# A change to a kernel

A Trainium2 kernel in raw Bass. Each change is traced through the code before it is run; then its result is given, and at the end why.

## The inputs

From the reference program:

~~~python
D_MODEL = 1024
BATCH = 1
SEQ = 512
DEPTH = 1
HEAD_DIM = 64
N_ATTN_HEADS = 8
N_HGRN_HEADS = 8
ATTN_WIDTH = N_ATTN_HEADS * HEAD_DIM
HGRN_WIDTH = N_HGRN_HEADS * HEAD_DIM
MIX_WIDTH = ATTN_WIDTH + HGRN_WIDTH
IN_PROJ_WIDTH = 3 * ATTN_WIDTH + 4 * HGRN_WIDTH
DILATED_CONFIGS = ((128, 1), (512, 4), (2048, 16))
ATTN_BLOCK = 128
HGRN_CHUNK = 32
N_GROUPS = 4
EXPERTS_PER_GROUP = 8
N_EXPERTS = N_GROUPS * EXPERTS_PER_GROUP
EXPERT_TOP_K = 2
D_EXPERT = 512
MOE_BLOCK = 128
EPS = 1e-6
DEPTH_2 = 2
GRID_W = 64
CTX_LEN = 256
N_EVEN = (DEPTH_2 + 1) // 2
N_ODD = DEPTH_2 // 2
D_FF = 4 * D_MODEL
N_MOD = 6
F32 = jnp.float32
MLA_HEADS = 8
MLA_NOPE = 64
MLA_ROPE = 32
MLA_V = 64
MLA_QK = MLA_NOPE + MLA_ROPE
MLA_Q_RANK = 3 * D_MODEL // 8
MLA_KV_RANK = D_MODEL // 4
ROPE_THETA = 10000.0
Q_BLOCK = 128
GLA_HEADS = 4
GLA_DK = 64
GLA_DV = 128
GLA_GATE_RANK = 16
GLA_GATE_NORM = 16.0
GLA_CHUNK = 64
GDN_HEADS = 8
GDN_DK = 64
GDN_DV = 128
GDN_CONV = 3
GDN_CHUNK = 64
def setup_inputs(seed=0):
    out = dict(first_inputs(seed))
    for name, value in second_inputs(seed + 1).items():
        if name != "x":
            out[name + "_2"] = value
    return out
def setup_inputs(seed=0):
    import zlib
    import numpy as np
    out = dict(_drawn_inputs(seed))
    spreads = {}
    factors = {'b_group': 4.838,
     'b_router': 4.939,
     'norm1_w_2': 2.678,
     'mla_q_norm_2': 8.0,
     'mla_w_uq_2': 3.189,
     'mla_kv_norm_2': 8.0,
     'gla_gate_bias_2': 8.0,
     'gla_o_norm_2': 7.632,
     'gdn_o_norm_2': 27.261,
     'norm2_w_2': 5.972}
    for name, (base, spread) in spreads.items():
        noise = np.random.default_rng([zlib.crc32(name.encode()), seed]).standard_normal(out[name].shape)
        drawn = base * np.exp(spread * noise) if base else spread * noise
        out[name] = jnp.asarray(drawn.astype(out[name].dtype))
    for name, factor in factors.items():
        out[name] = (out[name] * factor).astype(out[name].dtype)
    return out
~~~

## The kernel

This version passes the check below. Parts that the changes do not touch are left out, as marked.

~~~python
from contextlib import ExitStack
import numpy as np
import concourse.bass as bass
from concourse import mybir
class Parts:
    pass
P = 128
D = 1024
KT = D // P
S = 512
CTX = 256
TT = S + CTX
# ... lines 13 to 15 left out
FP = mybir.dt.float32
# ... lines 17 to 50 left out
    mult = ((dist >= 0) & (dist <= 128)) * 1.0 + ((dist >= 0) & (dist % 4 == 0)) + ((dist >= 0) & (dist % 16 == 0))
# ... lines 52 to 84 left out
def setup(nc, ctx, d):
    E = Parts()
    E.nc, E.d = nc, d
    E.ps = ctx.enter_context(nc.psum_tensor("ps", [P, 8 * BANK], FP))
    E.bank = lambda b, w=BANK, p=P: E.ps[0:p, b * BANK:b * BANK + w]
    E.hT = ctx.enter_context(nc.sbuf_tensor("hT", [P, KT, TT], FP))
    E.aT = ctx.enter_context(nc.sbuf_tensor("aT", [P, KT, TT], FP))
    E.vcol = ctx.enter_context(nc.sbuf_tensor("vcol", [P, 256], FP))
    E.base = ctx.enter_context(nc.sbuf_tensor("base", [P, 3 * P + 32], FP))
    E.ident, E.ones, E.blk64 = (E.base[:, i * P:(i + 1) * P] for i in range(3))
    E.fold = E.base[:, 3 * P:3 * P + 32]
    E.mod = ctx.enter_context(nc.sbuf_tensor("mod", [P, 2, 6 * KT, 2], FP))
    E.nw = ctx.enter_context(nc.sbuf_tensor("norm_weights", [P, 2, 2, KT, 2], FP))
    E.v = lambda name, i: E.vcol[:, VEC_AT[name] + i:VEC_AT[name] + i + 1]
    def sem(name):
        return nc.alloc_semaphore(name=name)
# ... lines 101 to 115 stand in the diff
            def _(sp):
                sp.dma_start(E.base[:], d["cst"][:, 0:3 * P + 32]).then_inc(base_in, 16)
                for t in range(4):
# ... lines 119 to 126 stand in the diff
                for u in range(8):
                    t, half = u // 2, u % 2
                    if half == 0:
                        pe.wait_ge(x_in[t], 16)
                    if u >= 6:
                        pe.wait_ge(x_dve if half else x_act, 1)
                    for i in range(4):
                        k = 4 * half + i
                        last = pe.transpose(E.bank(u % 6)[:, i * P:(i + 1) * P], xr[:, t, k * P:(k + 1) * P], E.ident)
                    last.then_inc(x_turned, 1)
                pe.wait_ge(vec_in, 32)
                for i in range(2):
                    last = pe.transpose(E.bank(7)[:, i * P:i * P + rows[i]], vrow[0:rows[i], i, :], E.ident[0:rows[i], 0:rows[i]])
                last.then_inc(vec_turned, 1)
# ... lines 141 to 153 stand in the diff
                for t in range(4):
                    act.wait_ge(x_in[t], 16)
                    act.activation(sq[:, t, :], xr[:, t, :], ACT.Square, accum_out=total[:, t:t + 1]).then_inc(squared, 1)
                    act.wait_ge(x_turned, 2 * t + 1)
                    act.activation(E.hT[:, 0:4, t * P:(t + 1) * P], E.bank(2 * t % 6).rearrange("p (k n) -> p k n", k=4), ACT.Copy).then_inc(x_act, 1)
                act.wait_ge(squared, 4)
# ... lines 160 to 168 stand in the diff
                    dve.wait_ge(x_turned, 2 * t + 2)
                    dve.tensor_copy(E.hT[:, 4:8, t * P:(t + 1) * P], E.bank((2 * t + 1) % 6).rearrange("p (k n) -> p k n", k=4)).then_inc(x_dve, 1)
                dve.wait_ge(base_in, 16)
                dve.wait_ge(rooted, 2)
                for t in range(4):
                    dve.tensor_scalar(diag[:, t, :], E.ident, rstd[:, t:t + 1], None, ALU.mult).then_inc(diagonal, 1)
                dve.wait_ge(vec_turned, 1)
                dve.tensor_copy(E.vcol[:, 0:N_VEC], E.bank(7, N_VEC))
def ring_of(E, c, name, ws, slots=2, at_once=True, room=None, early=0):
# ... lines 178 to 180 left out
    G.slots, G.ring = slots, c.enter_context(E.nc.sbuf_tensor(f"{name}_ring", [P, slots, width], FP)) if room is None else room
# ... lines 182 to 196 left out
class Squares:
    def __init__(self, E, name, T):
        self.E, self.T = E, T
        self.squared, self.added = E.sem(f"{name}_squared"), E.sem(f"{name}_squares_added")
# ... lines 201 to 206 left out
    def square(self, act, n):
        if n >= 2:
            act.wait_ge(self.added, max(1, n - 2))
        act.activation(self.square_of(self.E, n, self.T), self.E.hT[:, n, 0:self.T], ACT.Square).then_inc(self.squared, 1)
# ... lines 211 to 218 left out
class Normed:
    def __init__(self, E, c, name, T, scale, shift):
        sb = lambda n: c.enter_context(E.nc.sbuf_tensor(f"{name}_{n}", [P, KT, T], mybir.dt.float32r))
        self.E, self.T, self.scale, self.shift = E, T, scale, shift
        self.segs = [(0, S)] + ([(S, T)] if T > S else [])
        self.high, self.low = sb("x_high"), sb("x_low")
        self.summed, self.rooted, self.scaled, self.x_high, self.x_low = (E.sem(f"{name}_{x}") for x in (
            "summed", "rooted", "scaled", "x_high", "x_low"))
    def sums(self, pe):
        E = self.E
# ... lines 229 to 232 left out
    def root(self, act):
        E, rstd = self.E, Squares.sum_of(self.E, self.T)
        act.preload_act_table_set("natural_log_exp_and_others")
        act.wait_ge(self.summed, 1)
        act.activation(rstd, E.ps[:, 6 * BANK:6 * BANK + self.T], ACT.Ln, scale=1.0 / D, bias=EPS).then_inc(self.rooted, 1)
        act.wait_ge(self.rooted, 1)
        act.activation(rstd, rstd, ACT.Exp, scale=-0.5).then_inc(self.rooted, 1)
# ... lines 240 to 244 left out
    def lows(self, dve):
        E, rstd, ns = self.E, Squares.sum_of(self.E, self.T), len(self.segs)
        def scale(k):
            for s, (a, b) in enumerate(self.segs):
                dve.scalar_tensor_tensor(out=E.aT[:, k, a:b], in0=E.hT[:, k, a:b], scalar=self.scale(k, s), in1=rstd[:, a:b],
                                         op0=ALU.mult, op1=ALU.mult).then_inc(self.scaled, 1)
        dve.wait_ge(self.rooted, 2)
        scale(0)
        for k in range(KT):
            if k + 1 < KT:
                scale(k + 1)
            for s, (a, b) in enumerate(self.segs):
                dve.wait_ge(self.x_high, ns * k + s + 1)
                last = dve.scalar_tensor_tensor(out=self.low[:, k, a:b], in0=E.aT[:, k, a:b], scalar=self.shift(k, s),
                                                in1=self.high[:, k, a:b].bitcast(FP), op0=ALU.add, op1=ALU.subtract)
            last.then_inc(self.x_low, 1)
class NormedOpening(Normed):
# ... lines 262 to 264 left out
        pass
    def highs(self, act):
# ... lines 267 to 283 stand in the diff
        self.roots, self.weights = roots, c.enter_context(E.nc.sbuf_tensor(f"{name}_weights", [P, KT], FP))
        (self.copied, self.ctx_rooted, self.ctx_scaled, self.ctx_high, self.logged, self.squared_root, self.first_root, self.ratio,
         self.second_log, self.second_root, self.joint, self.weighed, self.whole, self.latent_out) = (E.sem(f"{name}_{x}") for x in (
             "copied", "ctx_rooted", "ctx_scaled", "ctx_high", "logged", "squared_root", "first_root", "ratio", "second_log",
# ... lines 288 to 290 left out
        self.both, self.ctx_root = at(7), E.aT[:, 7, S:TT]
    def sums(self, pe):
        E = self.E
        pe.wait_ge(self.copied, 1)
        for row, bank in ((0, 4), (64, 5)):
            last = pe.matmul(E.bank(bank), E.ones[row:row + 1, :], self.sums_out[row:row + 1, :], start=True, stop=True)
# ... lines 297 to 303 stand in the diff
        act.activation(self.ctx_root, self.ctx_root, ACT.Exp, scale=-0.5).then_inc(self.ctx_rooted, 1)
        act.wait_ge(self.summed, 1)
        act.activation(self.log, E.bank(4), ACT.Ln, scale=1.0 / D, bias=EPS).then_inc(self.logged, 1)
        act.wait_ge(self.logged, 1)
        act.activation(self.inverse, self.log, ACT.Exp, scale=-1.0).then_inc(self.squared_root, 1)
        act.activation(self.roots, self.log, ACT.Exp, scale=-0.5).then_inc(self.first_root, 1)
        act.wait_ge(self.ratio, 1)
        act.activation(self.root2, self.mean, ACT.Ln, scale=1.0 / D, bias=EPS).then_inc(self.second_log, 1)
        act.wait_ge(self.second_log, 1)
        act.activation(self.root2, self.root2, ACT.Exp, scale=-0.5).then_inc(self.second_root, 1)
    def highs(self, act):
# ... lines 315 to 354 stand in the diff
            pool.wait_ge(self.ctx_scaled, k + 1)
            pool.tensor_tensor(self.high[:, k, S:TT], E.aT[:, k, S:TT], self.shift(k, 1).to_broadcast([P, CTX]), ALU.add).then_inc(self.ctx_high, 1)
        pool.wait_ge(self.x_low, KT)
        for k in range(KT):
            pool.tensor_tensor(E.hT[:, k, 0:S], E.hT[:, k, 0:S], self.roots, ALU.mult).then_inc(self.latent_out, 1)
        for k in range(KT):
            pool.wait_ge(self.latent_out, k + 1)
            pool.tensor_tensor(E.hT[:, k, 0:S], E.hT[:, k, 0:S], E.v("norm_f_g", k).to_broadcast([P, S]), ALU.mult).then_inc(self.whole, 1)
def gemm(E, name, jobs, banks=8, split=None, ahead=None, normed=None, squares=None, then_fetch=None, then=None, stream=None):
    nc, sem = E.nc, E.sem
    full = sem(f"{name}_bank_full")
    ends, at = [], 0
# ... lines 367 to 375 left out
    panels, panel_of = [], []
# ... lines 377 to 384 left out
    with ExitStack() as c:
# ... lines 386 to 405 left out
            return [(who, max(n for (w_, n), (j, _) in zip(freed_at, units) if j == job and w_ == who))
                    for who in ("act", "dve") if any(w_ == who and j == job for (w_, _), (j, _) in zip(freed_at, units))]
# ... lines 408 to 413 stand in the diff
                G.fetch(sp)
            if stream:
                stream.fetch(sp, 0)
                stream.fetch(sp, 1)
            for j, job in enumerate(jobs):
                if j < slots:
                    continue
                if stream:
                    for g in stream.fetches(ends[j - slots - 1] if j > slots else 0, ends[j - slots]):
                        stream.fetch(sp, g)
                sp.wait_ge(full, ends[j - slots])
# ... lines 425 to 490 left out
        def part_of_panel(eng, me, p):
            if p >= len(panels):
                return
            j, n0, _, m = panels[p]
            w, high, low = tile(j)[:, :, n0:n0 + m], wh[:, p % parts, :, 0:m], wl[:, p % parts, :, 0:m]
            if me == "act":
                if G.early and p < 2:
                    eng.wait_ge(G.early, 16)
                else:
                    eng.wait_ge(loaded[j % slots], arrived(j))
                if p >= parts:
                    eng.wait_ge(full, panels[p - parts][2])
                eng.activation(high, w, ACT.Copy).then_inc(w_high, 1)
            else:
                eng.wait_ge(w_high, p + 1)
                eng.tensor_tensor(low, w, high.bitcast(FP), ALU.subtract).then_inc(w_low, 1)
        def evacuate(eng, me):
            if normed:
                if twice:
                    if me == "act":
# ... lines 511 to 522 stand in the diff
            elif split:
                part_of_panel(eng, me, 0)
                part_of_x(eng, me)
                part_of_panel(eng, me, 1)
            for u, (j, (_, who, ev, _)) in enumerate(units):
                if stream and me == "act" and u == 1:
                    stream.silu(eng)
                if who == me:
                    eng.wait_ge(full, u + 1)
                    ev(eng, u % banks).then_inc(freed[me], 1)
# ... lines 533 to 560 left out
def feature_unit(E, x, n0, m, t0, t1, who, ev, kt=KT):
# ... lines 562 to 564 left out
def token_unit(E, x, t0, n, who, ev, kt=KT, pick=None):
# ... lines 566 to 577 left out
def norm(E, name, src, dst, kt, width, T, scale, shift=None, segs=None):
    nc, sem = E.nc, E.sem
    segs = segs or [(0, T)]
    parts = [(0, min(T, BANK))] + ([(BANK, T)] if T > BANK else [])
    squared, summed, rooted, scaled = (sem(f"{name}_{x}") for x in ("squared", "summed", "rooted", "scaled"))
    with nc.sbuf_tensor(f"{name}_sq", [P, 2, T], FP) as sq, nc.sbuf_tensor(f"{name}_rstd", [P, T], FP) as rstd, \
# ... lines 584 to 613 left out
def gated_norm(E, name, o, dst, tiles, T, width, summer, scale, gate, gate_T=None):
    nc, sem = E.nc, E.sem
    squared, summed, rooted, scaled = (sem(f"{name}_{x}") for x in ("squared", "summed", "rooted", "scaled"))
    per = -(-T // BANK)
    parts = [(0, min(T, BANK))] + ([(BANK, T)] if T > BANK else [])
    with nc.sbuf_tensor(f"{name}_sq", [P, 2, T], FP) as sq, nc.sbuf_tensor(f"{name}_rstd", [P, tiles, T], FP) as rstd, \
# ... lines 620 to 681 left out
        nc, sem = E.nc, E.sem
        self.E = E
# ... lines 684 to 727 left out
        E, b0 = self.E, VEC_AT["ada_b_2"] + 48 * layer
# ... lines 729 to 738 left out
def attention_and_hgrn(E, room, project):
    nc, d, sem = E.nc, E.d, E.sem
    hT, aT = E.hT, E.aT
    with ExitStack() as c:
        sb = lambda n, s: c.enter_context(nc.sbuf_tensor(n, s, FP))
        qkv = sb("a_qkv", [P, 12, S])
        qT, kT, V = (qkv[:, 4 * i:4 * i + 4] for i in range(3))
        H = Parts()
        H.q, later = sb("h_q", [P, 4, S]), sb("h_rest", [P, 2, KT * S])
# ... lines 748 to 754 stand in the diff
        def group(g, kind, dst, ev):
            units = []
# ... lines 757 to 776 left out
        def forget(n):
            def run(act, ps):
                if n == 0:
                    act.wait_ge(stream.full, FIRST)
# ... lines 781 to 783 left out
        gemm(E, "proj1", [group(0, "f", qT, lambda n: act_copy(qT[:, n, :], scale=-0.125)), group(1, "f", kT, None), by_features(2),
                          followed(group(3, "f", H.q, silu(H.q)), turns(2, V)), by_features(5),
                          followed(group(4, "f", H.f, forget), turns(4, H.i)), group(6, "f", H.gate, silu(H.gate))], banks=7, ahead=ring, normed=normed,
             stream=stream)
        ahead.close()
        stream.rows = sb("ada_rows", [P, 512])
        H.dec, H.attn = sb("hg_dec", [P, 4, S // 32]), sb("dil_o", [P, 4, S])
# ... lines 791 to 797 stand in the diff
    def ev(n, s, a, b):
        def run(dve, ps):
            if gate is None:
                return dve.tensor_tensor(E.hT[:, n, a:b], E.hT[:, n, a:b], ps, ALU.add)
            return dve.scalar_tensor_tensor(out=E.hT[:, n, a:b], in0=ps, scalar=gate(n, s), in1=E.hT[:, n, a:b],
                                            op0=ALU.mult, op1=ALU.add)
        return run
    gemm(E, name, [dict(w=kn(w[:, g * 512:(g + 1) * 512]),
# ... lines 806 to 821 stand in the diff
        sc, pT = sb("dil_sc", [P, 3, 2, 512]), sb("dil_pT", [P, 2, 2, 512])
        neg, tot, inv = sb("dil_neg", [P, n, 2]), sb("dil_tot", [P, n, 2]), sb("dil_inv", [P, n, 2])
        lb, omlb = sb("hg_lb", [P, 4]), sb("hg_omlb", [P, 4])
        L_of = lambda t: (units[t][1] + 1) * P
        group_of = lambda u: FIRST + 2 * (u // 4) + u % 4
        last_of_batch = [u for u in range(n) if units[u][1] < 2 and group_of(u) == stream.BATCH - 1][0]
        with nc.Block() as block:
# ... lines 829 to 839 left out
            def _(pool):
# ... lines 841 to 844 left out
                def low(j):
                    pool.tensor_tensor(H.key[:, j, :], H.key[:, j, :], omlb[:, j:j + 1].to_broadcast([P, S]), ALU.mult).then_inc(key_low, 1)
                def end_keys(j):
                    pool.wait_ge(key_low, j + 1)
                    pool.wait_ge(key_end, j + 1)
                    pool.tensor_tensor(H.k_end[:, j, :], H.k_end[:, j, :], H.key[:, j, :], ALU.mult).then_inc(products, 1)
                def in_keys(j):
                    pool.wait_ge(key_in, j + 1)
                    pool.tensor_tensor(H.k_in_tile(j), H.k_in_tile(j), H.key[:, j, :].rearrange("p (a t) -> p a t", a=2), ALU.mult).then_inc(products, 1)
                def queries(j):
                    pool.wait_ge(b_exp, j + 1)
                    pool.tensor_tensor(H.q[:, j, :], H.q[:, j, :], H.f[:, j, :], ALU.mult).then_inc(products, 1)
                pool.wait_ge(bounds, 4)
                for t in range(n + 2):
# ... lines 859 to 866 left out
                        in_keys(j - 1)
                    if r == 1 and j:
# ... lines 869 to 875 stand in the diff
                            pe.wait_ge(biased, 2 * (t - 1))
                        for h2 in range(2):
                            lo = 64 * h2
                            last = pe.matmul(E.bank(2 * (t % 2) + h2, L_of(t)), qT[lo:lo + 64, j, i * P:(i + 1) * P],
                                             kT[lo:lo + 64, j, 0:L_of(t)], start=True, stop=True)
# ... lines 881 to 894 left out
                    if t >= 3:
# ... lines 896 to 901 left out
                        for k in range(i + 1):
                            for h2 in range(2):
                                h = 2 * j + h2
                                last = pe.matmul(E.ps[64 * h2:64 * h2 + 64, 6 * BANK + i * P:6 * BANK + (i + 1) * P], V[:, k, h * 64:(h + 1) * 64],
                                                 pT[:, u % 2, h2, k * P:(k + 1) * P], start=(k == 0), stop=(k == i), skip_group_check=True)
                        last.then_inc(summed, 1)
                    if t - 2 == last_of_batch:
                        stream.fold(pe, 0)
            @block.scalar
            def _(act):
                act.preload_act_table_set("natural_log_exp_and_others")
# ... lines 913 to 918 stand in the diff
                        if u >= 2:
                            act.wait_ge(summed, u - 1)
# ... lines 921 to 926 left out
                    if t >= 3 and units[t - 3][1] == 3:
                        j = units[t - 3][0]
                        act.wait_ge(summed, t - 2)
                        act.activation(H.attn[:, j, :], E.bank(6), ACT.Copy).then_inc(taken, 1)
                    if t < n:
                        j = t // 4
                        if t % 4 == 0:
                            act.wait_ge(gated, j + 1)
                            act.activation(H.f[:, j, :], H.f[:, j, :], ACT.Ln).then_inc(logged, 1)
                        if t % 4 == 2:
                            act.wait_ge(rest, j + 1)
                            act.activation(H.k_end[:, j, :], H.k_end[:, j, :], ACT.Exp).then_inc(key_end, 1)
                            act.activation(H.dec[:, j, :], H.dec[:, j, :], ACT.Exp).then_inc(dec_exp, 1)
                            act.activation(H.k_in_tile(j), H.f[:, j, :].rearrange("p (a t) -> p a t", a=2), ACT.Exp, scale=-1.0).then_inc(key_in, 1)
                            act.wait_ge(key_in, j + 1)
                            act.activation(H.f[:, j, :], H.f[:, j, :], ACT.Exp).then_inc(b_exp, 1)
# ... lines 943 to 992 left out
def hgrn(E, qkv, H, stream, project):
    nc, d, sem = E.nc, E.d, E.sem
    C, NC = 32, S // 32
    aT = E.aT
# ... lines 997 to 1000 left out
    with ExitStack() as c:
        sb = lambda nm, s: c.enter_context(nc.sbuf_tensor(nm, s, FP))
        mask, dS, decx, AT = sb("hg_mask", [P, P]), sb("hg_dS", [P, 64, NC]), sb("hg_decx", [P, 64, NC]), sb("hg_AT", [P, 2, 2, S])
        sq, rstd, asq, arstd = sb("hg_sq", [P, 2, S]), sb("hg_rstd", [P, 2, S]), sb("dil_sq", [P, 4, S]), sb("dil_rstd", [P, S])
# ... lines 1005 to 1188 left out
                def scale(j):
                    dve.wait_ge(rooted, 2 * j + 2)
                    dve.scalar_tensor_tensor(out=aT[:, 4 + j, 0:S], in0=oT[:, j, :], scalar=E.v("hgrn_norm_g", j), in1=rstd[:, j % 2, :],
                                             op0=ALU.mult, op1=ALU.mult).then_inc(scaled, 1)
# ... lines 1193 to 1229 left out
    nc, d, sem = E.nc, E.d, E.sem
    with ExitStack() as c:
        sb = lambda n, s, dt=FP: c.enter_context(nc.sbuf_tensor(n, s, dt))
# ... lines 1233 to 1240 left out
        summed, rooted, scaled, logits, biased, by_token, v, a, ranked, turned, copied, high = (sem(f"route_{x}") for x in (
            "summed", "rooted", "scaled", "logits", "biased", "by_token", "dve", "act", "ranked", "turned", "copied", "high"))
# ... lines 1243 to 1386 left out
def experts(E, R):
    nc, d, sem = E.nc, E.d, E.sem
    FT = D_EXP // P
    FR = mybir.dt.float32r
    with ExitStack() as c:
        sb = lambda n, s, dt=FP: c.enter_context(nc.sbuf_tensor(n, s, dt))
# ... lines 1393 to 1406 left out
        with nc.Block() as block:
# ... lines 1408 to 1543 left out
            def _(dve):
# ... lines 1545 to 1569 left out
                def turn_(q, par, follow):
                    for n in range(KT):
                        dve.wait_ge(scattered, 8 * q + n + 1)
                        dve.tensor_tensor(E.hT[:, n, 0:S], E.hT[:, n, 0:S], E.bank(4 + n % 4), ALU.add).then_inc(added, 1)
# ... lines 1574 to 1600 left out
        last_in, last_out, squared, square_in = (sem(f"exp_last_{n}") for n in ("scattered", "added", "squared", "square_in"))
        lsq = sg[:].rearrange("p (a n) -> p a n", a=1), hid[:].rearrange("p (a n) -> p a n", a=1)
        bank_of = lambda n: (n + 6) % 8
        with nc.Block() as block:
            @block.tensor
            def _(pe):
# ... lines 1607 to 1609 left out
                for n in range(KT):
                    pe.wait_ge(squared, n + 1)
                    pe.matmul(E.bank(6), sum_w[:, n, :], lsq[n % 2][:, 0, :], start=(n == 0), stop=(n == KT - 1)).then_inc(square_in, 1)
                    if n == 1:
# ... lines 1614 to 1619 stand in the diff
                        act.wait_ge(square_in, n - 1)
                    act.activation(lsq[n % 2][:, 0, :], E.hT[:, n, 0:S], ACT.Square).then_inc(squared, 1)
            @block.vector
            def _(dve):
                for n in range(KT):
                    dve.wait_ge(last_in, n + 1)
                    dve.tensor_tensor(E.hT[:, n, 0:S], E.hT[:, n, 0:S], E.bank(bank_of(n)), ALU.add).then_inc(last_out, 1)
# ... lines 1627 to 1633 left out
    nc, d, sem = E.nc, E.d, E.sem
    with ExitStack() as c:
        sb = lambda n, s, dt=FP: c.enter_context(nc.sbuf_tensor(n, s, dt))
        R = Parts()
        R.wr, R.bias, R.iota, R.before, R.slot = sb("r_w", [P, KT, 36]), sb("r_bias", [36, 1]), sb("r_iota", [P, 8]), sb("r_before", [P, P]), \
# ... lines 1639 to 1654 left out
        room = c.enter_context(E.nc.sbuf_tensor("ring", [P, 2, KT * 512], FP))
# ... lines 1656 to 1659 left out
MW = 256
# ... lines 1661 to 1670 left out
        sb = lambda n: c.enter_context(E.nc.sbuf_tensor(f"{name}_{n}", [P, 2, KT, MW], FR))
        self.high, self.low = sb("w_high"), sb("w_low")
        self.ring, self.loaded = ring.ring[:].rearrange("p s (k n) -> p s k n", k=KT), ring.loaded
# ... lines 1674 to 1688 left out
        ring = ring_of(E, c, "mlp0", [mlp_weight(E, 0, g) for g in range(2)], at_once=False)
# ... lines 1690 to 1703 left out
def output_and_mlp(E, c, layer, T, w, ring, ahead, fetch, follow=None):
    with ExitStack() as c1:
        W = WeightParts(E, c1, f"mlp{layer}", ring)
        with ExitStack() as c2:
            if len(ahead.places) < 2:
                ahead.places.append(c2.enter_context(E.nc.sbuf_tensor(f"wout{layer + 2}_room", [P, 2, KT * MW], FP)))
# ... lines 1710 to 1713 left out
        ring.base = 16 * CHUNKS * D_FF // CHUNKS // MW
# ... lines 1715 to 1727 left out
        ring = ring_of(E, c1, "mlp1", [mlp_weight(E, 1, g) for g in range(2)], at_once=False)
        output_and_mlp(E, c1, 1, S, w, ring, project, ring.fetch)
def mlp(E, layer, T, W, end, ring, next_weights):
    nc, d, sem = E.nc, E.d, E.sem
# ... lines 1732 to 1735 left out
    HT, ST, NT = CW // P, CW // MW, MW // P
# ... lines 1737 to 1740 left out
    with ExitStack() as c:
        sb = lambda n, s, dt=FP: c.enter_context(nc.sbuf_tensor(f"{name}_{n}", s, dt))
        wh, wl, w_high, w_low = W.high, W.low, W.w_high, W.w_low
        normed = Normed(E, c, name, T, lambda k, s: E.nw[:, layer, 1, k, s:s + 1], lambda k, s: E.mod[:, layer, 24 + k, s:s + 1])
        xh, xl, x_low = normed.high, normed.low, normed.x_low
        hh, hl = sb("h_high", [P, HT, T], FR), sb("h_low", [P, HT, T], FR)
        r, sq = sb("relu", [P, NT, T]), sb("square", [P, NT, T])
        (full, relus, squares, h_high, h_low, added) = (sem(f"{name}_{x}") for x in (
            "full", "relu", "squared", "h_high", "h_low", "added"))
        bank = lambda st, n, s, w: E.bank(4 * (st % 2) + 2 * n + s, w)
# ... lines 1751 to 1857 left out
def even_mixer(E, ring, project):
    nc, d, sem = E.nc, E.d, E.sem
    w = d["even_w_in_2"][0]
    aT = E.aT
    segs = [(0, S), (S, TT)]
    with ExitStack() as c:
        sb = lambda n, s: c.enter_context(nc.sbuf_tensor(n, s, FP))
# ... lines 1865 to 1881 left out
        ahead = c.enter_context(ExitStack())
        ring = ring_of(E, ahead, "proj2", ws, at_once=False, early=2 * P)
        ring.pending = True
        normed = NormedTwice(E, ahead, "even", lambda k, s: E.nw[:, 0, 0, k, s:s + 1], lambda k, s: E.mod[:, 0, k, s:s + 1], kpe[:, 0:S])
# ... lines 1886 to 1907 left out
        ], ahead=ring, normed=normed, then_fetch=fetch)
        ahead.close()
        qh, V, X.ukv = sb("mla_q", [P, HEADS, TT]), sb("mla_v", [P, 6, 512]), sb("mla_ukv", [P, 2, HEADS * P])
# ... lines 1911 to 1914 left out
def mla_units(E, qh, kh, V, project):
    nc, sem = E.nc, E.sem
    units = [(j, i, h2, 0 if i < 4 else S) for j in range(4) for i in range(6) for h2 in range(2)]
    n = len(units)
    scored, maxed, exped, inverted, divided, turned, evac_a, evac_v, summed, latent_out, ctx_out = (sem(f"mla_{x}") for x in (
        "scored", "maxed", "exped", "inverted", "divided", "turned", "evac_act", "evac_dve", "summed", "latent_out", "ctx_out"))
    with ExitStack() as c:
        sb = lambda nm, s: c.enter_context(nc.sbuf_tensor(nm, s, FP))
# ... lines 1923 to 2033 left out
def gla_and_queries(E, X, cq, ckv, gq, gk, gv, gg, glow, qh, V, gate_dram):
    nc, d, sem = E.nc, E.d, E.sem
# ... lines 2036 to 2041 left out
    sq, rstd = lambda n: E.aT[:, n, :], lambda n: E.aT[:, 5 + n, :]
    wide = lambda b: E.ps[:, b * BANK:b * BANK + TT]
    with ExitStack() as c:
        sb = lambda n, s: c.enter_context(nc.sbuf_tensor(n, s, FP))
# ... lines 2046 to 2300 left out
                def scale(x, first, count, r, gain):
                    dve.wait_ge(rooted, 2 * r + 2)
                    for k in range(count):
                        dve.scalar_tensor_tensor(out=x[:, k, :], in0=x[:, k, :], scalar=E.v(gain, k), in1=rstd(r), op0=ALU.mult,
                                                 op1=ALU.mult).then_inc(scaled, 1)
# ... lines 2306 to 2365 left out
def keys_and_gates(E, X, ckv, kpe, qh, kh, oT, gate_dram):
    nc, d, sem = E.nc, E.d, E.sem
    segs = [(0, S), (S, TT)]
    sq, rstd, dst = (lambda k: E.aT[:, 6 + k % 2, :]), (lambda k: E.aT[:, k, :]), (lambda k: E.aT[:, 4 + k, :])
    wide = lambda k: E.ps[:, 2 * (k % 2) * BANK:2 * (k % 2) * BANK + TT]
    units = [(h, a, b) for h in range(HEADS) for a, b in segs]
    with ExitStack() as c:
        sb = lambda n, s: c.enter_context(nc.sbuf_tensor(n, s, FP))
        cos, sin, rot, part = sb("cos", [P, S]), sb("sin", [P, S]), sb("rot", [P, 32]), sb("rope_part", [P, 2, S])
        gg = sb("gla_gate_back", [P, 4, TT])
        gated, gate_in, loaded, squared, summed, logged, rooted, scaled, unit, unit_out, swapped, partner, owned, done = (sem(f"kag_{n}") for n in (
# ... lines 2377 to 2451 left out
                def scale(k):
                    dve.wait_ge(rooted, k + 1)
                    dve.scalar_tensor_tensor(out=dst(k), in0=oT[:, k, :], scalar=E.v("gla_o_norm_2", 0), in1=rstd(k), op0=ALU.mult,
                                             op1=ALU.mult).then_inc(scaled, 1)
# ... lines 2456 to 2485 left out
def odd_mixer(E, ring, conv_room, project):
    nc, d, sem = E.nc, E.d, E.sem
    w = d["gdn_w_in_2"][0]
    gate_dram = nc.dram_tensor("gdn_gate", [P, KT, S], FP).ap()
    with ExitStack() as c:
        sb = lambda n, s: c.enter_context(nc.sbuf_tensor(n, s, FP))
# ... lines 2492 to 2503 left out
        normed = Normed(E, c2, "odd", TT, lambda k, s: E.nw[:, 1, 0, k, s:s + 1], lambda k, s: E.mod[:, 1, k, s:s + 1])
# ... lines 2505 to 2507 left out
        gemm(E, "proj3", [dict(w=ws[g],
                               units=[feature_unit(E, E.aT, n * P, P, 0, S, "act", silu(gate[:, 2 * g + n, :]))
                                      for n in range(2)]) for g in range(4)] + [
            dict(w=ws[4], units=[feature_unit(E, E.aT, 0, 32, a, b, "dve", dve_copy(ab[:, a:b]))
                                 for a, b in ((0, S), (S, TT))])],
             ahead=ring, normed=normed, then_fetch=lambda sp: gates.fetch(sp, conv, normed))
        G.kt = own[:, 0:NCH * 256].rearrange("p (c j a n) -> p c j a n", c=NCH, j=2, a=2)
        G.S = own[:, NCH * 256:NCH * 256 + 2048].rearrange("p (i n) -> p i n", i=2)
# ... lines 2516 to 2525 left out
        self.E, self.U, self.eye, self.loaded = E, U, eye, E.sem("delta_cst")
        self.lev = E.hT[:, 0:LEVELS, S:S + P]
    def fetch(self, sp):
        E = self.E
# ... lines 2530 to 2536 left out
        self.E, self.G, self.gate, self.ab, self.gate_dram = E, G, gate, ab, gate_dram
# ... lines 2538 to 2540 left out
        self.loaded, self.stored, self.spread, self.cum, self.a, self.v = (E.sem(f"gates_{n}") for n in ("loaded", "stored", "spread", "cum", "act", "dve"))
        self.raw = E.bank(6, 16 * NCH).rearrange("p (s z i n) -> p s z i n", s=NCH, z=2, i=2)
        self.prm_bank = E.bank(6)[:, 16 * NCH:16 * NCH + 16]
        bank = lambda at, n: E.bank(7)[:, at:at + n]
# ... lines 2545 to 2547 left out
        E, d = self.E, self.E.d
# ... lines 2549 to 2573 left out
        E, G = self.E, self.G
# ... lines 2575 to 2634 left out
def short_conv(E, w, q, k, vc, xh, xl, ring, own, gates, constants):
    nc, d, sem = E.nc, E.d, E.sem
# ... lines 2637 to 2639 left out
    sq, rstd = ([own[:, at + TT * i:at + TT * i + TT] for i in range(2)] for at in (3072, 3072 + 2 * TT))
    squared, summed, rooted, used, turned, keys_out = (sem(f"l2_{x}") for x in ("squared", "summed", "rooted", "used", "turned", "keys_out"))
    loaded, ring = ring.loaded, ring.ring[:].rearrange("p s (k n) -> p s k n", k=KT)
    with ExitStack() as c:
        sb = lambda n, s: c.enter_context(nc.sbuf_tensor(n, s, FP))
# ... lines 2645 to 2808 left out
def delta(E, G, O, room, more, gate_dram, project, constants):
    nc, d, sem = E.nc, E.d, E.sem
    with ExitStack() as c:
        sb = lambda n, s: c.enter_context(nc.sbuf_tensor(n, s, FP))
# ... lines 2813 to 2840 left out
        both = lambda t: t.rearrange("p (b n) -> p b n", b=2)
# ... lines 2842 to 2846 left out
        uu, ws, vna, vnv, ds, st, sg, oo, oadd, gate_in, os_, squared, rooted, normed_p, normed_v, turned = (sem(f"delta_{n}") for n in (
# ... lines 2848 to 2852 left out
        def after(eng, s_, u, i=1, per=1):
            if u >= 0:
                eng.wait_ge(s_[u % 2], per * (u // 2) + i)
        def after_lat(eng, s_, u, per=1):
# ... lines 2857 to 3152 left out
                    dve.tensor_tensor(blocks(b["E"]).rearrange("p (z i) n -> p z i n", z=2), region(u, 1).rearrange("p z (i n) -> p z i n", n=64),
                                      G.GC[:, u, :].rearrange("p (z i) -> p z i", z=2).unsqueeze(3).to_broadcast([P, 2, 4, 64]),
                                      ALU.subtract).then_inc(t1[u % 2], 1)
# ... lines 3156 to 3396 left out
~~~

## The check

Each version is built for the chip and then run in the instruction-level simulator with its race detector on. The run must end, and the outputs must be finite and agree with the reference within bounds. A version can fail by a data race, a semaphore race, a deadlock, NaN or inf, wrong values, a read of memory that it has not written, or a refusal by the build. The simulator fills memory that was never written with NaN and refuses most reads of bytes that still belong to an earlier tile.

## Change 1, to the kernel above

~~~diff
--- before.py
+++ after.py
@@ -101,15 +101,17 @@
     E.sem = sem
     E.cst = lambda name: d["cst"][:, CST_AT[name][0]:CST_AT[name][0] + CST_AT[name][1]]
     return E
-def opening(E, ring):
+def context_rows(E):
+    return E.hT[:, :, S:TT].rearrange("p k (t n) -> p t k n", t=2)
+def opening(E, ring, ctx_in):
     nc, d, sem = E.nc, E.d, E.sem
     rows = (P, N_VEC - P)
-    base_in, vec_in, ctx_in, x_in = sem("base_loaded"), sem("vec_loaded"), sem("ctx_loaded"), [sem(f"x_loaded{t}") for t in range(4)]
-    vec_turned, x_turned, x_act, x_dve, ctx_turned, squared, rooted, diagonal = (sem(f"open_{x}") for x in (
-        "vec_turned", "x_turned", "x_act", "x_dve", "ctx_turned", "squared", "rooted", "diagonal"))
+    base_in, vec_in, x_in = sem("base_loaded"), sem("vec_loaded"), [sem(f"x_loaded{t}") for t in range(4)]
+    vec_turned, x_turned, x_act, x_dve, squared, rooted, diagonal = (sem(f"open_{x}") for x in (
+        "vec_turned", "x_turned", "x_act", "x_dve", "squared", "rooted", "diagonal"))
     with ExitStack() as c:
         sb = lambda n, s: c.enter_context(nc.sbuf_tensor(n, s, FP))
-        vrow, xr, cr, sq = sb("vec_rows", [P, 2, P]), sb("x_rows", [P, 4, D]), sb("ctx_rows", [P, 2, D]), sb("x_squares", [P, 4, D])
+        vrow, xr, sq = sb("vec_rows", [P, 2, P]), sb("x_rows", [P, 4, D]), sb("x_squares", [P, 4, D])
         total, rstd, diag = sb("x_total", [P, 4]), sb("x_rstd", [P, 4]), sb("x_diag", [P, 4, P])
         with nc.Block() as block:
             @block.sync
@@ -119,8 +121,9 @@
                     sp.dma_start(xr[:, t, :], d["x"][0][t * P:(t + 1) * P, :]).then_inc(x_in[t], 16)
                 for i in range(2):
                     sp.dma_start(vrow[0:rows[i], i, :], d["vec"][i * P:i * P + rows[i], :]).then_inc(vec_in, 16)
-                sp.dma_start(cr[:], d["ctx_2"][0].rearrange("(t p) n -> p t n", p=P)).then_inc(ctx_in, 16)
                 ring.fetch(sp)
+                for t in range(2):
+                    sp.dma_start(context_rows(E)[:, t], d["ctx_2"][0][t * P:(t + 1) * P, :].rearrange("p (k n) -> p k n", n=P)).then_inc(ctx_in, 16)
             @block.tensor
             def _(pe):
                 pe.wait_ge(base_in, 16)
@@ -141,13 +144,6 @@
                 for t in range(4):
                     pe.wait_ge(diagonal, t + 1)
                     pe.matmul(E.bank(6)[:, t * P:(t + 1) * P], E.ones, diag[:, t, :], start=True, stop=True)
-                pe.wait_ge(ctx_in, 16)
-                for u in range(4):
-                    pe.wait_ge(x_dve if u % 2 else x_act, u // 2 + 2)
-                    for i in range(4):
-                        k = 2 * u + i // 2
-                        last = pe.transpose(E.bank(2 + u)[:, i * P:(i + 1) * P], cr[:, i % 2, k * P:(k + 1) * P], E.ident)
-                    last.then_inc(ctx_turned, 1)
             @block.scalar
             def _(act):
                 act.preload_act_table_set("natural_log_exp_and_others")
@@ -160,9 +156,6 @@
                 act.activation(rstd[:], total[:], ACT.Ln, scale=1.0 / D, bias=EPS).then_inc(rooted, 1)
                 act.wait_ge(rooted, 1)
                 act.activation(rstd[:], rstd[:], ACT.Exp, scale=-0.5).then_inc(rooted, 1)
-                for u in range(4):
-                    act.wait_ge(ctx_turned, u + 1)
-                    act.activation(E.hT[:, 2 * u:2 * u + 2, S:TT], E.bank(2 + u).rearrange("p (k n) -> p k n", k=2), ACT.Copy)
             @block.vector
             def _(dve):
                 for t in range(4):
@@ -267,17 +260,19 @@
         for k in range(KT):
             act.wait_ge(self.scaled, k + 1)
             act.activation(self.high[:, k, :], self.E.aT[:, k, 0:S], ACT.Copy).then_inc(self.x_high, 1)
-    def lows(self, dve):
+    def lows(self, dve, panels):
         E = self.E
         def scale(k):
             dve.scalar_tensor_tensor(out=E.aT[:, k, 0:S], in0=E.hT[:, k, 0:S], scalar=self.scale(k, 0), in1=E.bank(6),
                                      op0=ALU.mult, op1=ALU.mult).then_inc(self.scaled, 1)
         scale(0)
+        panels()
         for k in range(KT):
-            if k + 1 < KT:
-                scale(k + 1)
             dve.wait_ge(self.x_high, k + 1)
             dve.tensor_tensor(self.low[:, k, :], E.aT[:, k, 0:S], self.high[:, k, :].bitcast(FP), ALU.subtract).then_inc(self.x_low, 1)
+            for ahead in ((1, 2) if k == 0 else (k + 2,)):
+                if ahead < KT:
+                    scale(ahead)
 class NormedTwice(Normed):
     def __init__(self, E, c, name, scale, shift, roots):
         Normed.__init__(self, E, c, name, TT, scale, shift)
@@ -297,7 +292,6 @@
         last.then_inc(self.summed, 1)
     def root(self, act):
         E = self.E
-        act.preload_act_table_set("natural_log_exp_and_others")
         act.activation(self.sums_out, E.bank(6), ACT.Copy).then_inc(self.copied, 1)
         act.activation(self.ctx_root, E.bank(7, CTX), ACT.Ln, scale=1.0 / D, bias=EPS).then_inc(self.ctx_rooted, 1)
         act.wait_ge(self.ctx_rooted, 1)
@@ -315,40 +309,45 @@
         for k in range(KT):
             act.wait_ge(self.scaled, k + 1)
             act.activation(self.high[:, k, 0:S], self.E.aT[:, k, 0:S], ACT.Identity, bias=self.shift(k, 0)).then_inc(self.x_high, 1)
+    def context(self, dve, k):
+        E = self.E
+        dve.scalar_tensor_tensor(out=E.aT[:, k, S:TT], in0=E.hT[:, k, S:TT], scalar=self.scale(k, 1), in1=self.ctx_root,
+                                 op0=ALU.mult, op1=ALU.mult).then_inc(self.ctx_scaled, 1)
     def before_weights(self, dve):
         E = self.E
         g = VEC_AT["norm_f_g"]
         dve.tensor_tensor(self.weights[:], E.vcol[:, g:g + KT], E.nw[:, 0, 0, :, 0], ALU.mult).then_inc(self.weighed, 1)
-        def context(k):
-            dve.scalar_tensor_tensor(out=E.aT[:, k, S:TT], in0=E.hT[:, k, S:TT], scalar=self.scale(k, 1), in1=self.ctx_root,
-                                     op0=ALU.mult, op1=ALU.mult).then_inc(self.ctx_scaled, 1)
         dve.wait_ge(self.ctx_rooted, 2)
         for k in range(3):
-            context(k)
+            self.context(dve, k)
         dve.wait_ge(self.squared_root, 1)
         dve.tensor_tensor(self.mean, E.bank(5), self.inverse, ALU.mult).then_inc(self.ratio, 1)
-        for k in range(3, KT):
-            context(k)
+        for k in range(3, 5):
+            self.context(dve, k)
         dve.wait_ge(self.second_root, 1)
         dve.wait_ge(self.first_root, 1)
         dve.tensor_tensor(self.both, self.root2, self.roots, ALU.mult).then_inc(self.joint, 1)
         dve.wait_ge(self.joint, 1)
         dve.wait_ge(self.weighed, 1)
-    def lows(self, dve):
+    def lows(self, dve, panels):
         E = self.E
         def scale(k):
             dve.scalar_tensor_tensor(out=E.aT[:, k, 0:S], in0=E.hT[:, k, 0:S], scalar=self.weights[:, k:k + 1], in1=self.both,
                                      op0=ALU.mult, op1=ALU.mult).then_inc(self.scaled, 1)
         scale(0)
+        panels()
         for k in range(KT):
-            if k + 1 < KT:
-                scale(k + 1)
+            if 1 <= k < 4:
+                self.context(dve, k + 4)
             dve.wait_ge(self.ctx_high, k + 1)
             dve.wait_ge(self.x_high, k + 1)
             for s, (a, b) in enumerate(self.segs):
                 last = dve.scalar_tensor_tensor(out=self.low[:, k, a:b], in0=E.aT[:, k, a:b], scalar=self.shift(k, s),
                                                 in1=self.high[:, k, a:b].bitcast(FP), op0=ALU.add, op1=ALU.subtract)
             last.then_inc(self.x_low, 1)
+            for ahead in ((1, 2) if k == 0 else (k + 2,)):
+                if ahead < KT:
+                    scale(ahead)
     def beside(self, pool):
         E = self.E
         for k in range(KT):
@@ -408,6 +407,7 @@
         if panels:
             G.split_done = w_low
         twice = isinstance(normed, NormedTwice)
+        between = twice or isinstance(normed, NormedOpening)
         @block.sync
         def _(sp):
             if G.pending:
@@ -511,12 +511,15 @@
                         normed.root(eng)
                     else:
                         normed.before_weights(eng)
-                part_of_panel(eng, me, 0)
-                part_of_panel(eng, me, 1)
+                if me == "act" or not between:
+                    part_of_panel(eng, me, 0)
+                    part_of_panel(eng, me, 1)
                 if me == "act":
                     if not twice:
                         normed.root(eng)
                     normed.highs(eng)
+                elif between:
+                    normed.lows(eng, lambda: [part_of_panel(eng, me, p) for p in range(2)])
                 else:
                     normed.lows(eng)
                 part_of_panel(eng, me, 2)
@@ -748,7 +751,8 @@
         H.f, H.i, H.gate, H.key = (later[:, i // 2, 4 * S * (i % 2):4 * S * (i % 2 + 1)].rearrange("p (n t) -> p n t", n=4) for i in range(4))
         w = d["w_in"][0]
         ring = ring_of(E, c, "proj1", [kn(w[:, g * S:(g + 1) * S]) for g in range(7)], at_once=False, room=room, early=2 * P)
-        opening(E, ring)
+        ctx_in = sem("ctx_loaded")
+        opening(E, ring, ctx_in)
         stream = Modulation(E, c, later, room)
         ahead = c.enter_context(ExitStack())
         normed = NormedOpening(E, ahead, "n1", S, lambda k, s: E.v("norm1_g", k), None)
@@ -791,7 +795,7 @@
         H.k_in = lambda j, t: aT[:, 2 * j + t // 2, S + P * (t % 2):S + P * (t % 2) + P]
         H.k_in_tile = lambda j: aT[:, 2 * j:2 * j + 2, S:TT]
         H.k_end = aT[:, 4:8, 0:S]
-        dilated(E, qT, kT, V, H, stream)
+        dilated(E, qT, kT, V, H, stream, ctx_in)
         hgrn(E, qkv, H, stream, project)
 def resid_gemm(E, name, w, x, T, gate, squares=None, then_fetch=None, then=None, ahead=None):
     segs = [(0, S)] + ([(S, T)] if T > S else [])
@@ -806,16 +810,17 @@
                         units=[feature_unit(E, x, n * P, P, a, b, "dve", ev(4 * g + n, s, a, b))
                                for n in range(4) for s, (a, b) in enumerate(segs)]) for g in range(2)],
          split=(x, KT, T), squares=squares, then_fetch=then_fetch, then=then, ahead=ahead)
-def dilated(E, qT, kT, V, H, stream):
+def dilated(E, qT, kT, V, H, stream, ctx_in):
     nc, d, sem = E.nc, E.d, E.sem
     C, NC = 32, S // 32
     units = [(j, i) for j in range(4) for i in range(4)]
     n = len(units)
     bias_in, reset_in = [sem(f"dil_bias{j}") for j in range(4)], sem("dil_reset")
     (scored, biased, exped, inverted, divided, turned, turn_act, turn_dve, summed, taken, bounds, bound_exp, gated, logged, cum,
-     ends, rest, key_in, b_exp, key_end, dec_exp, key_low, products) = (sem(f"dil_{x}") for x in (
+     ends, rest, key_in, b_exp, key_end, dec_exp, key_low, products, ctx_turned, ctx_out) = (sem(f"dil_{x}") for x in (
          "scored", "biased", "exped", "inverted", "divided", "turned", "turn_act", "turn_dve", "summed", "taken", "bounds", "bound_exp",
-         "gated", "logged", "cum", "ends", "rest", "key_in", "b_exp", "key_end", "dec_exp", "key_low", "products"))
+         "gated", "logged", "cum", "ends", "rest", "key_in", "b_exp", "key_end", "dec_exp", "key_low", "products", "ctx_turned",
+         "ctx_out"))
     with ExitStack() as c:
         sb = lambda nm, s: c.enter_context(nc.sbuf_tensor(nm, s, FP))
         bias, reset = sb("dil_bias", [P, HEADS, 512]), sb("hg_reset", [P, S])
@@ -869,7 +874,22 @@
                         queries(j - 1)
             @block.tensor
             def _(pe):
+                def context(u):
+                    for i in range(4):
+                        k = 2 * u + i // 2
+                        last = pe.transpose(E.bank(4 + u % 3)[:, i * P:(i + 1) * P], context_rows(E)[:, i % 2, k], E.ident)
+                    last.then_inc(ctx_turned, 1)
                 for t in range(n + 3):
+                    if t == 1:
+                        pe.wait_ge(ctx_in, 32)
+                        for u in range(3):
+                            context(u)
+                    if t == 2:
+                        pe.wait_ge(ctx_out, 1)
+                        context(3)
+                        pe.wait_ge(ctx_out, 3)
+                    if t == 3:
+                        pe.wait_ge(ctx_out, 4)
                     if t < n:
                         j, i = units[t]
                         if t >= 2:
@@ -913,6 +933,9 @@
                 act.wait_ge(bounds, 1)
                 act.activation(lb[:], lb[:], ACT.Exp).then_inc(bound_exp, 1)
                 for t in range(n + 3):
+                    for u in ((0, 1), (2, 3))[t - 1] if t in (1, 2) else ():
+                        act.wait_ge(ctx_turned, u + 1)
+                        act.activation(E.hT[:, 2 * u:2 * u + 2, S:TT], E.bank(4 + u % 3).rearrange("p (k n) -> p k n", k=2), ACT.Copy).then_inc(ctx_out, 1)
                     if 2 <= t <= n + 1:
                         u = t - 2
                         act.wait_ge(turned, u + 1)
@@ -1614,6 +1637,7 @@
                         pe.matmul(E.bank(7, CTX), E.ones, ctx_sum, start=True, stop=True)
             @block.scalar
             def _(act):
+                act.preload_act_table_set("natural_log_exp_and_others")
                 for n in range(KT):
                     act.wait_ge(last_out, n + 1)
                     if n >= 2:
~~~

### Trace

1. Hunks in order.
- `context_rows` views `hT[:, :, S:TT]` as p, t, k, n. `opening` loses `cr`, `ctx_turned`, the four context transposes and the ACT copies. SP loads the context rows straight into `hT`.
- `NormedOpening.lows` takes `panels`, and its scales are issued in a new order.
- `NormedTwice.root` loses its table preload. `context(k)` becomes a method, with 5 to 7 moved into `lows`.
- `gemm` gains `between`.
- `ctx_in` is passed on to `dilated`.
- `dilated` gains `ctx_turned`, `ctx_out`, PE transposes into banks 4, 5, 6 and 4, and ACT copies.
- The last experts block gains a preload on ACT.

2. DMA layout. For t = 0, `d["ctx_2"][0][0:128]` viewed as p, k, n goes to `hT[p, k, 512 + n]`; for t = 1 it goes to columns 640 to 767. Both shapes are [128, 8, 128], with partitions in dim 0 and a contiguous last dim. Two increments of 16 make 32, and the only printed wait is `pe.wait_ge(ctx_in, 32)`, the full total. The Trainium skill warns that intermediate values of a shared DMA semaphore prove nothing; 32 of 32 is final. This closes.

3. Does anything read those columns between `opening` and `dilated`? The opening's normalisation uses `E.hT[:, k, 0:S]` only, and `H.k_in` lives in `aT`. The opening's remaining writers use `t * P:(t + 1) * P` with t below 4, thus columns below 512. No printed reader or writer collides.

4. Opening's removed waits. The PE waits on `x_dve` and `x_act` at `u // 2 + 2` went with the transposes into banks 2 to 5 that they protected. Bank 6's diagonal matmuls precede the removed part and keep `pe.wait_ge(diagonal, t + 1)`. No wait on the old `ctx_turned` remains in the printed code. The ACT queue ends with the second `rooted` increment, and DVE waits for `rooted` at 2.

5. `NormedOpening.lows`: issue is scale 0, panels 0 and 1, low 0, scales 1 and 2, low 1, scale 3, and so on; low 5, scale 7; low 6; low 7. Can it deadlock? ACT issues panels 0 and 1 before `highs`, needing only `loaded` or `early`. DVE's panels wait on `w_high` at 1 and 2, which ACT supplies without DVE. Then high k needs `scaled` at k + 1: scale 0 is issued before low 0, scale 3 before low 2. Counts keep their order, so nothing waits in a ring. Bank 6 is read by scale 7 before low 7, so a gemm unit reaching bank 6 after earlier units used all eight k slices comes later; the PE loop itself is left out.

6. `NormedTwice`: contexts 0 to 4 come early; 5, 6 and 7 at k = 1, 2, 3. Low 5 waits `ctx_high` at 6, which needs `ctx_scaled` 6, issued at k = 1. `ctx_root` sits in `aT[:, 7, S:TT]`, which context 7 overwrites last, so the earlier contexts read it intact. `both` is `at(7)`, and if that is `aT[:, 7, 0:S]`, scale 7 is still the last scale. Pool waits `ctx_scaled` at k + 1 and uses the same count order. ACT's order is root, panels, highs, none of them needing a DVE panel. This closes.

7. Table preload. The removed preload in `root` is replaced by one in the experts' last block, shortly before the even mixer. The Trainium skill says a compiler pass normally puts a load before activations that need one. No value change follows.

8. Context transposes in `dilated`. For u = 0: i = 0..3 gives k = 0, 0, 1, 1 and tile 0, 1, 0, 1, into 128-column pieces of bank 4. The copy `rearrange("p (k n) -> p k n", k=2)` puts 256 tokens per k, so channel k*128 + n lands on partition n. ACT overwrites `hT[:, 0:2, S:TT]` only after `ctx_turned` 1, when u = 0's four reads are done. For u = 3: k = 6, 6, 7, 7. Values are right, and in-place use is ordered.

9. Semaphores by hand.
- PE at t = 1: turns u = 0, 1, 2 into banks 4, 5, 6. ACT at t = 1 copies u = 0 and 1, `ctx_out` 2.
- PE at t = 2: waits `ctx_out` 1, turns u = 3 into bank 4 (4 + 3 % 3), waits `ctx_out` 3.
- ACT at t = 2: copies u = 2 (`ctx_out` 3), waits `ctx_turned` 4, copies u = 3 from bank 4 (`ctx_out` 4), then `act.wait_ge(turned, u + 1)` with u = 0.
- PE at t = 3: waits `ctx_out` 4.

No cycle shows.

10. Who else uses these banks? Scores take `2 * (t % 2) + h2`, banks 0 to 3. Sums go to bank 6 from t = 3, after `ctx_out` 3, so u = 2's copy is done. Probability transposes must sit in what is left. `pT` is `[P, 2, 2, 512]`, up to 512 fp32 per head, hence a whole bank per head and two banks per unit. Bank 7 is kept out of the projection by `banks=7` while the modulation stream runs. That points to banks 4 and 5; the lines 881 to 894 that name them are left out.

11. When is the first probability transpose? ACT at t = 2 waits for `turned` 1, and sums of unit t - 3 start at t = 3, so unit 0's transposes belong to PE's t = 2 iteration. Before them stands only `pe.wait_ge(ctx_out, 3)`. Value 3 is reached by u = 2's copy, one instruction before ACT reads u = 3 out of bank 4. The wait for 4 comes only at t = 3.

12. Could another wait order it? Unit 0's transposes need its divided scores, which need its exponentials. ACT must issue those before it waits on `turned` 1. The printed ACT order puts the turned part of t = 2 straight after the two context copies, so the exponentials of unit 0 belong to an earlier trip, ahead of copies u = 2 and 3. `divided` then carries no knowledge of `ctx_out` 4. The score wait `biased, 2 * (t - 1)` concerns DVE only. Nothing printed orders ACT's read of bank 4 before PE's write. The Trainium skill says a PE write and a ScalarE read of one bank and quadrant at once is a collision, disjoint columns included.

13. Weighing. Layouts, counts, queue orders and operands close. The exposed place is bank 4 at t = 2: context slice u = 3 is awaited one iteration late, while unit 0's probability transposes most likely write that bank. The left-out bank numbers keep some doubt. The forecast is a data race between PE and ACT on PSUM bank 4; wrong values in `hT[:, 6:8, S:TT]` could only come behind it.

Verdict before the run: it fails with a data race (chance of passing: 40 in 100).

### Result

The version failed with a data race.

~~~text
PsumBankConflict: PSUM bank conflict (core 0): PE WRITE(ps) and the earlier Activation READ(ps) both use PSUM bank 4, partitions 0-31, and nothing orders them: the earlier instruction is Activation instruction #88 and engine PE is only synchronized with Activation instructions through #87.
Prior Instruction I-1852 : ACT Activation wait:S[dil_ctx_turned]>=4 out=[dt.float32@hT_set+5120:[[6144, 128], [768, 2], [1, 256]]] in=[dt.float32@ps_set+2048:[[4096, 128], [1, 512]], 0, 1, 0] func=ActivationFunctionType.Copy  update:S[dil_ctx_out]++1
Current Instruction I-1472 :  PE Matmult wait:S[dil_divided]>=1 out=[dt.float32@ps_set+2048:[[4096, 128], [1, 128]]] in=[dt.float32@base_set:[[416, 128], [1, 128]], dt.float32@dil_sc_set:[[3072, 128], [1, 128]]] start_tensor_calc=True stop_tensor_calc=True is_transpose=True tile_size=(128, 128) tile_position=(0, 0) 
~~~

## Trying a fix

Steps 11 and 12 found it: Activation #88 is the u = 3 copy (`dil_ctx_turned` >= 4), PE's transpose is unit 0's (`dil_divided` >= 1), and offset 2048 is bank 4. PE's knowledge ends at #87, `ctx_out` 3. The repair tried makes PE wait for 4 at t = 2.

~~~diff
--- before.py
+++ after.py
@@ -888,6 +888,4 @@
                         pe.wait_ge(ctx_out, 1)
                         context(3)
-                        pe.wait_ge(ctx_out, 3)
-                    if t == 3:
                         pe.wait_ge(ctx_out, 4)
                     if t < n:
~~~

PE issues `context(3)` before the wait, and ACT copies u = 2 and 3 before `act.wait_ge(turned, u + 1)`, so count 4 arrives without further help from PE and no new cycle appears. All four copies then precede every later PE write to banks 4, 5 and 6, and the old wait at t = 3 is redundant. A later fault that the race hid, in the reordered `NormedTwice.lows` or the moved preload, is the remaining risk. Chance of passing: 87 in 100.

The patched version passed the check.

The run confirms that the patch cures the race in the simulator; the patched version was not run on a chip. The wait also orders the scores of PE's t = 2 trip, which write banks 0 and 1, after the copy of slice 3, which the race did not require. The in-loop context work stays in place.

## Why change 1 failed

The deciding rule is the one in the message: two engines use one PSUM bank and quadrant and nothing orders them; if they do so at once they collide, as step 12 names. The hardware does not arbitrate; the run ends with status 1004, and colliding reads mostly return wrong data. Before the change the context slices were turned in `opening`, each into its own bank of 2 to 5, away from the probability transposes in `dilated`. A run on the chip could go wrong in that way if the two overlap; none was made. The message's transpose also writes columns that the copy reads, so without any overlap a transpose that lands first would put probabilities into slice 3.

The trace in hindsight. Steps 11 and 12 decided it, and their counts of `ctx_out` hold when recounted. One count in step 1 is wrong: the removed context transposes are sixteen, in four groups of four. Step 10 inferred banks 4 and 5 by elimination, and step 12 placed the exponentials of unit 0 by inference, both over left-out lines; the message settles that a transpose of `dil_sc` writes bank 4 with no order against the copy. The pass of the patched version bears out, in the simulator, what steps 3 to 7 closed. The trace named no second fault, and none showed; its possible wrong values in `hT` would have been a consequence of this one.

To carry over. When copies out of PSUM are slipped into a pipelined loop, check that the next access from another engine to the same bank and quadrant, a read as well as a write, is ordered after the last copy that reads it, by a wait for that copy's count or through a chain of waits; a wait one count short leaves the reused bank open unless something else orders the two.
